# Two-layer trunk of gated, state-space, convolution and recurrent mixers with feed-forward blocks

A Trainium2 kernel in Tile, and a series of changes to it. Each change is traced through the code, then its result is given.

The kernel keeps activations as eight tiles of 128 by 1024 fp32 values and runs two mixer layers, each followed by a squared-ReLU feed-forward block whose two multiplications are each built from seven Winograd-style products. The operands of the weight products are split into a high and a low part, so each 128-row step of such a product is three matmuls that accumulate in a PSUM bank. Activations share the 34 slots of tag `s`, weights pass through tags `wr` and `wo`, and PSUM is divided into four `mm` and four `sm` banks. Generators in `self.steps` are advanced by `unit` to interleave vector work with matmuls. Tile derives the semaphores from the traced reads and writes, and gives a tile its slot at its first write.

## The inputs

The reference program's inputs, by name, type and shape:

~~~text
x: float32 [1, 1024, 1024]
even_w_in: float32 [1, 1024, 4624]
even_w_out: float32 [1, 2048, 1024]
ssd_conv_w: float32 [1, 4, 1536]
ssd_conv_b: float32 [1, 1536]
ssd_dt_bias: float32 [1, 16]
ssd_a_log: float32 [1, 16]
ssd_d: float32 [1, 16]
ssd_norm_g: float32 [1, 1024]
gmlp_ln_g: float32 [1, 1024]
gmlp_ln_b: float32 [1, 1024]
gmlp_w_s: float32 [1, 8, 128, 128]
gmlp_b_s: float32 [1, 8, 128]
odd_w_in: float32 [1, 1024, 6144]
odd_w_out: float32 [1, 2048, 1024]
conf_conv_w: float32 [1, 31, 1024]
conf_conv_b: float32 [1, 1024]
conf_ln_g: float32 [1, 1024]
conf_ln_b: float32 [1, 1024]
hgrn_lb_logits: float32 [1, 1024]
hgrn_norm_g: float32 [1, 1024]
mix_norm_g: float32 [2, 1024]
ffn_norm_g: float32 [2, 1024]
ffn_w1: float32 [2, 1024, 4096]
ffn_w2: float32 [2, 4096, 1024]
final_norm_g: float32 [1024]
~~~

## The kernel

This version passes the check below. Parts that the changes do not touch are left out, as marked.

~~~python
from collections import deque
import concourse.bass as bass
import concourse.tile as tile
from concourse import mybir
F32 = mybir.dt.float32
F32R = mybir.dt.float32r
BF16 = mybir.dt.bfloat16
U32 = mybir.dt.uint32
AF = mybir.ActivationFunctionType
ALU = mybir.AluOpType
PSUM = bass.MemoryType.PSUM
DRAM = bass.MemoryType.DRAM
P = 128
D = 1024
T = 1024
HALF = 512
NT = 8
EPS = 1e-5
FF = 4096
WB = 1040
VEC = [
    ("mixg0", 8), ("mixg1", 8), ("ffng0", 8), ("ffng1", 8), ("fing", 8),
# ... lines 23 to 25 left out
VOFF, NV = {}, 0
# ... lines 27 to 29 left out
def hs(half):
    return slice(half * HALF, (half + 1) * HALF)
HP = 500
SEGW = (slice(0, 512), slice(512, 768), slice(768, 1024))
SEGS = tuple(slice(i, i + 256) for i in range(0, 1024, 256))
def R(ap):
    return ap.bitcast(F32R)
def bcast_mid(ap, n):
    return ap.unsqueeze(1).broadcast_to([ap.shape[0], n, ap.shape[1]])
def bcast_last(ap, n):
    return ap.unsqueeze(2).broadcast_to([ap.shape[0], ap.shape[1], n])
class Trunk:
    def __init__(self, tc, a, out, nslots=34, nwr=3, nwh=4, nhs=7, nsq=2, nh2=10, nlow=3, stop=None):
# ... lines 43 to 46 left out
        self.steps = deque()
        self.lows = deque()
        self.bg = deque()
        self.part = 0
        self.uid = 0
        self.ngroups = 0
    def nm(self, s):
        self.uid += 1
        return f"{s}{self.uid}"
    def slot(self, name="s"):
        return self.sp.tile([P, 1024], F32, tag="s", name=self.nm(name))
    def mm_ps(self):
        return self.psA.tile([P, HALF], F32, tag="mm", name=self.nm("mm"))
    def sm_ps(self):
        return self.psB.tile([P, HALF], F32, tag="sm", name=self.nm("sm"))
    def small(self, shape, tag, bufs=2, dt=F32):
        if shape == [P, 256]:
            return self.kp.tile(shape, F32, tag="h2", bufs=self.nh2, name=self.nm(tag))
        if shape == [P, HALF] or shape[1:] == [4, P]:
            sq = tag == "sq"
            t = self.kp.tile([P, HALF], F32, tag=tag if sq else "hs", bufs=self.nsq if sq else self.nhs, name=self.nm(tag))
            return t if len(shape) == 2 else t.rearrange("p (a b) -> p a b", b=P)
        if shape == [P, P]:
            return self.kp.tile(shape, F32, tag="qs", bufs=14, name=self.nm(tag))
        return self.kp.tile(shape, dt, tag=tag, bufs=bufs, name=self.nm(tag))
    def v(self, name, i):
        o = VOFF[name] + i
        return self.vec[:, o:o + 1]
    def split(self, t, h, lo):
        self.nc.scalar.copy(R(h), t)
        return self.nc.vector.tensor_tensor(R(lo), t, h, ALU.subtract)
    def wop(self, name):
        return self.wp.tile([P, WB], F32, tag="wo", bufs=2 * self.nwh, name=self.nm(name))
    def wraw(self, src):
        t = self.wp.tile([P, WB], F32, tag="wr", bufs=self.nwr, name=self.nm("wr"))
        self.nc.sync.dma_start(t[:, :src.shape[1]], src)
        return t
    def wload(self, src, hp=HP):
        n = src.shape[1]
        t = self.wraw(src)
        h, lo = self.wop("wh"), self.wop("wl")
        with self.tc.high_priority(hp):
            self.split(t[:, :n], h[:, :n], lo[:, :n])
        return h, lo
    def unit(self, nsteps=1, nlow=0):
        self.part += nsteps
        while self.part >= 1:
            self.part -= 1
            while self.steps:
                try:
                    next(self.steps[0])
                    break
                except StopIteration:
                    self.steps.popleft()
            else:
                break
        for _ in range(nlow):
            if self.lows:
                self.lows.popleft()()
    def drain(self):
        while self.steps:
            for _ in self.steps.popleft():
                pass
    def drain_low(self):
        while self.lows:
            self.lows.popleft()()
    def dense(self, ps, w, acts, r, w0=0, ws=P, first=True, last=True):
        wh, wl = w
        n = len(acts)
        for k, (ah, al) in enumerate(acts):
            c = slice(w0 + k * ws, w0 + k * ws + P)
            mm = self.nc.tensor.matmul
            mm(ps, R(wh[:, c]), R(ah[:, r]), start=(first and k == 0), stop=False)
            mm(ps, R(wh[:, c]), R(al[:, r]), start=False, stop=False)
            mm(ps, R(wl[:, c]), R(ah[:, r]), start=False, stop=(last and k == n - 1))
    def dense_tok(self, ps, ws, acts, t, n):
        r = slice(t * P, (t + 1) * P)
        mm = self.nc.tensor.matmul
        for k, (ah, al) in enumerate(acts):
            wh, wl = ws[k // 4]
            c = slice((k % 4) * n, (k % 4) * n + n)
            mm(ps[:, :n], R(ah[:, r]), R(wh[:, c]), start=(k == 0), stop=False)
            mm(ps[:, :n], R(ah[:, r]), R(wl[:, c]), start=False, stop=False)
            mm(ps[:, :n], R(al[:, r]), R(wh[:, c]), start=False, stop=(k == len(acts) - 1))
    def lnexp(self, after):
        with self.tc.issue_after(after.ins):
            self.nc.scalar.preload_act_table_set("natural_log_exp_and_others")
    def rstd(self, src, out, scale, shape):
        nc = self.nc
        vv = self.small(shape, "rs_v%d" % shape[1])
        tt = self.small(shape, "rs_t%d" % shape[1])
        nc.vector.tensor_scalar(vv, src, scale, EPS, ALU.mult, ALU.add)
        nc.scalar.activation(tt, vv, AF.Ln)
        nc.scalar.activation(out, tt, AF.Exp, scale=-0.5)
        nc.scalar.activation(tt, out, AF.Square)
        nc.vector.tensor_tensor(tt, tt, vv, ALU.mult)
        nc.vector.tensor_scalar(tt, tt, -0.5, 1.5, ALU.mult, ALU.add)
        nc.vector.tensor_tensor(out, out, tt, ALU.mult)
    def psum_parts(self, acc, r):
        n = r.stop - r.start
        ps = self.sm_ps()[:, :n]
        self.nc.tensor.matmul(ps, self.ones, acc[:, r], start=True, stop=True)
        return ps
    def norm_start(self, X, g, split=True):
        return dict(X=X, g=g, acc=None, lo=[None] * NT, hi=[None] * NT, split=split)
    def norm_sq(self, st, i, r):
        nc = self.nc
        if st["acc"] is None:
            st["acc"] = self.slot("acc")
        if r.start not in st.setdefault("begun", set()):
            st["begun"].update(range(r.start, r.stop))
            nc.scalar.activation(st["acc"][:, r], st["X"][i][:, r], AF.Square)
        else:
            t = self.small([P, r.stop - r.start], "sq")
            self.sq = nc.scalar.activation(t, st["X"][i][:, r], AF.Square)
            nc.vector.tensor_tensor(st["acc"][:, r], st["acc"][:, r], t, ALU.add)
    def norm_fac(self, st, r):
        n = r.stop - r.start
        ps = self.psum_parts(st["acc"], r)
        rs = self.small([P, n], "rs")
        with self.tc.high_priority(self.hpr):
            self.rstd(ps, rs, 1.0 / D, [P, n])
        return rs
    def norm_tile(self, st, r, rs, i):
        nc, split = self.nc, st["split"]
        if st["lo"][i] is None:
            st["lo"][i] = self.slot("hl")
            if split:
                st["hi"][i] = self.slot("hh")
        lo = st["lo"][i][:, r]
        t = self.small([P, r.stop - r.start], "nt") if split else lo
        nc.vector.scalar_tensor_tensor(t, st["X"][i][:, r], self.v(st["g"], i), rs, ALU.mult, ALU.mult)
        if split:
            self.split(t, st["hi"][i][:, r], lo)
        else:
            nc.sync.dma_start(self.out[i][:, r], lo)
    def norm_fin(self, st, r):
        rs = self.norm_fac(st, r)
        for i in range(NT):
            self.norm_tile(st, r, rs, i)
    def scaled_split(self, x, g, h, lo):
        self.nc.scalar.activation(R(h), x, AF.Copy, scale=g)
        self.nc.vector.scalar_tensor_tensor(R(lo), x, g, h, ALU.mult, ALU.subtract)
    def norm_rows(self, st, square=False):
        for half in range(2):
            r = hs(half)
            ps = self.psum_parts(st["acc"], r)
            rs = st["acc"][:, r]
            self.rstd(ps, rs, 1.0 / D, [P, HALF])
            if square:
                self.nc.scalar.activation(rs, rs, AF.Square)
    def wino_start(self, X, g, spill):
        return dict(X=X, g=g, acc=None, spill=spill, ops={}, late=[])
    def wino_ops(self, st, r, k):
        nc, X, tt = self.nc, st["X"], self.nc.vector.tensor_tensor
        n = r.stop - r.start
        def op(name, src, q):
            if (name, k) not in st["ops"]:
                st["ops"][name, k] = self.slot(name)
            t = st["ops"][name, k]
            self.split(src, t[:, q], t[:, HALF + q.start:HALF + q.stop])
# ... lines 208 to 221 left out
        def late(name):
            if name == "T3":
                tt(y, z, y, ALU.subtract)
            op(name, {"T1": b11, "T3": y, "B22": z, "T4": b21}[name], q)
        st["late"].append(late)
    def acts(self, st):
        return list(zip(st["hi"], st["lo"]))
    def out_chunk(self, wsrc, acts, X, norm=None, fill=0, segs=(hs(0), hs(1))):
        nc = self.nc
        wino = norm is not None and "ops" in norm
        def one(w, ob, r):
            n = r.stop - r.start
            for oo in range(2):
                o = ob * 2 + oo
                ps = self.mm_ps()[:, :n]
                for j, ac in enumerate(acts):
                    self.dense(ps, w[j], ac, r, w0=oo * P, ws=256, first=(j == 0), last=(j == len(acts) - 1))
                with self.tc.high_priority(HP):
                    nc.vector.tensor_tensor(X[o][:, r], X[o][:, r], ps, ALU.add)
                    if norm is not None and not wino:
                        self.norm_sq(norm, o, r)
                if wino:
                    nc.scalar.dma_start(norm["spill"][o][:, r], X[o][:, r])
                    self.norm_sq(norm, o, r)
            self.unit(fill)
        if norm is None:
            for ob in range(4):
                w = [self.wload(src[ob]) for src in wsrc]
                one(w, ob, hs(0))
                one(w, ob, hs(1))
        else:
            ws = [[self.wload(src[ob]) for src in wsrc] for ob in range(4)]
            for j, r in enumerate(segs):
                for ob in (0, 2, 1, 3):
                    one(ws[ob], ob, r)
                    if wino and ob >= 2:
                        self.wino_ops(norm, r, 2 * ob - 4)
                        self.wino_ops(norm, r, 2 * ob - 3)
                    if not wino and j > 0 and ob == 2:
                        self.norm_fin(norm, segs[j - 1])
    def combine(self, w):
        n = w.shape[0]
        s = [self.dp.tile([n, P, T], F32, name=self.nm("ws")) for _ in range(4)]
        a11, a12, a21, a22 = (w[:, i] for i in range(4))
        add = dict(accum_op=ALU.add)
        for dst, src, kw in ((s[0], a21, {}), (s[1], a11, {}), (s[2], a11, {}), (s[3], a12, {}), (s[0], a22, add),
                             (s[1], s[0], add), (s[3], s[1], add), (s[2], a21, add)):
            for u in range(n):
                self.bg.append((dst[u], src[u], kw))
        self.wsum = s
    def background(self, ap, n):
        if not self.bg:
            return
        t = self.kp.tile([P, 1], F32, tag="gate", bufs=1, name=self.nm("gate"))
# ... lines 276 to 280 left out
    def ffn_in(self, l, st, hid, load):
        nc, ops, tt = self.nc, st["ops"], self.nc.vector.tensor_tensor
        w1, nhead = self.a["w1"][l], self.nhead
        L, H = slice(0, HALF), slice(HALF, 2 * HALF)
        def prod(ps, w, name, first, last):
            for k in range(4):
                b = ops[name, k]
                c = slice(k * P, k * P + P)
                cl = slice(HALF + k * P, HALF + k * P + P)
                mm = nc.tensor.matmul
                mm(ps, R(w[:, c]), R(b[:, L]), start=(first and k == 0), stop=False, skip_group_check=not first)
                mm(ps, R(w[:, c]), R(b[:, H]), start=False, stop=False, skip_group_check=not first)
                mm(ps, R(w[:, cl]), R(b[:, L]), start=False, stop=(last and k == 3), skip_group_check=not first)
        def weights():
            def op(src):
                t = self.wop("wq")
                with self.tc.high_priority(HP):
                    self.split(src, t[:, L], t[:, H])
                return t
            def comb(x, y, f):
                t = self.small([P, HALF], "ws")
                with self.tc.high_priority(HP):
                    tt(t, x, y, f)
                return t
# ... lines 305 to 322 left out
        def nextw(ahead=4):
            while len(wq) <= ahead:
                t = next(wsrc, None)
                if t is None:
                    break
                wq.append(t)
            return wq.popleft()
        def snap(ps):
            t = self.small([P, HALF], "snap")
            with self.tc.high_priority(HP):
                nc.scalar.copy(t, ps)
            return t
        def square(t, src=None):
            self.last_relu = nc.scalar.activation(t, t if src is None else src, AF.Relu)
            nc.scalar.activation(t, t, AF.Square)
        def put(name, u, src, eng=nc.scalar):
            eng.dma_start(hid[name][u // 2][:, u % 2 * HALF:u % 2 * HALF + HALF], src)
        def neg_sub(o, x, w):
            nc.vector.scalar_tensor_tensor(o, x, -1.0, w, ALU.mult, ALU.subtract)
        def unit(u, ws):
            pa, pb = self.mm_ps(), self.sm_ps()
            prod(pa, ws(), "B11", True, True)
            prod(pb, ws(), "B21", True, True)
            h0 = self.slot("hid")
            s1 = snap(pa)
            tt(h0[:, L], s1, pb, ALU.add)
            square(h0[:, L])
            put("B11", u, h0[:, L])
            yield
            prod(pa, ws(), "T2", False, True)
            s2 = snap(pa)
            pc = self.mm_ps()
            prod(pc, ws(), "T1", True, True)
            s5 = snap(pc)
            prod(pa, ws(), "T3", False, True)
            s3 = snap(pa)
            h1 = self.slot("hid")
            tt(h1[:, H], s3, s5, ALU.add)
            square(h1[:, H])
            put("B22", u, h1[:, H])
            prod(pc, ws(), "B22", False, True)
            tt(h0[:, H], s2, pc, ALU.add)
            square(h0[:, H])
            h2 = self.slot("hid")
            tt(h2[:, H], h0[:, L], h0[:, H], ALU.subtract)
            put("N1", u, h2[:, H], nc.gpsimd)
            neg_sub(h2[:, L], h2[:, H], h1[:, H])
            put("N2", u, h2[:, L], nc.gpsimd)
            tt(h0[:, H], h1[:, H], h0[:, H], ALU.subtract)
            put("T3", u, h0[:, H], nc.gpsimd)
            prod(pa, ws(), "T4", False, True)
            square(h1[:, L], pa)
            put("B21", u, h1[:, L])
            neg_sub(h2[:, L], h2[:, L], h1[:, L])
            put("N4", u, h2[:, L], nc.gpsimd)
# ... lines 378 to 393 left out
    def ffn(self, l, st, xd, norm_g):
        nc, tt = self.nc, self.nc.vector.tensor_tensor
        w2 = self.a["w2"][l]
        L, H = hs(0), hs(1)
        hid = {n: self.dp.tile([NT, P, T], F32, name=self.nm("hid")) for n in ("B11", "B21", "N2", "N1", "T3", "B22", "N4")}
        ws = self.wsum
        ready = {}
        def hload(name, m):
            t, hh, hl = self.slot("ft"), self.slot("fh"), self.slot("fl")
            nc.gpsimd.dma_start(t, hid[name][m])
            with self.tc.high_priority(HP):
                self.split(t, hh, hl)
            ready[name, m] = hh, hl
        def early(_):
            for m in range(4):
                hload("B11", m)
        self.ffn_in(l, st, hid, early)
        rs = st["acc"]
        X = [self.slot("x") for _ in range(NT)]
        box = {}
        def prod(ps, w, name, c, first, cols):
            mm = nc.tensor.matmul
            wh, wl = w
            for k in range(8):
                hh, hl = ready[name, c * 4 + k // 2]
                r = slice(k % 2 * HALF + cols.start, k % 2 * HALF + cols.stop)
                cw = slice(k * P, k * P + P)
                st_, sp_ = first and c == 0 and k == 0, (c == 1 or name == "N4") and k == 7
                out = ps[:, cols]
                part = cols.stop - cols.start < HALF
                mm(out, R(wh[:, cw]), R(hh[:, r]), start=st_, stop=part, skip_group_check=not first)
                mm(out, R(wh[:, cw]), R(hl[:, r]), start=False, stop=part, skip_group_check=not first)
                mm(out, R(wl[:, cw]), R(hh[:, r]), start=False, stop=part or sp_, skip_group_check=not first)
        def fin(i, r, ps, sign):
            x = X[i][:, r]
            t = self.small([P, r.stop - r.start], "xr")
            if ps is None:
                nc.sync.dma_start(t, xd[i][:, r])
            with self.tc.high_priority(HP):
                if ps is None:
                    tt(x, x, rs[:, r], ALU.mult)
                    tt(x, t, x, ALU.add if sign > 0 else ALU.subtract)
                else:
                    tt(t, ps, rs[:, r], ALU.mult)
                    tt(x, x, t, ALU.add if sign > 0 else ALU.subtract)
                self.norm_sq(box["norm"], i, r)
        def copy(x, ps):
            with self.tc.high_priority(HP):
                nc.scalar.copy(x, ps)
        def add(x, ps):
            with self.tc.high_priority(HP):
                tt(x, x, ps, ALU.add)
        pa, pc = [None] * 4, [None] * 4
        plan = (("B11", w2[:, 0]), ("B21", w2[:, 1]), ("N2", ws[1]), ("N1", ws[0]), ("T3", ws[2]), ("B22", ws[3]),
                ("N4", w2[:, 3]))
        order = [(n, c) for n in range(7) for c in range(2)]
        def ask(i):
            if i < len(order):
                n, c = order[i]
                for m in range(4 * c, 4 * c + 4):
                    if (plan[n][0], m) not in ready:
                        hload(plan[n][0], m)
        ask(0)
        for i, (n, c) in enumerate(order):
            name, wsrc = plan[n]
            ask(i + 1)
            if i == 2:
                box["norm"] = norm_g(X)
            if n == 5 and c == 0:
                for o in range(4, NT):
                    nc.sync.dma_start(X[o][:, L], xd[o][:, L])
            if n == 6 and c == 1:
                w = [self.wload(wsrc[2 * o + c]) for o in range(4)]
                for r in SEGS[:2]:
                    for o in range(4):
                        prod(pa[o], w[o], name, c, False, r)
                        fin(o + 4, r, pa[o][:, r], -1)
                    if r.start == 0:
                        self.norm_fin(box["norm"], r)
                continue
            for o in range(4):
                w = self.wload(wsrc[2 * o + c])
                if c == 0 and n == 0:
                    pa[o] = self.mm_ps()
                elif c == 0 and n in (1, 3):
                    pc[o] = self.sm_ps()
                ps = pc[o] if n in (1, 3, 5) else pa[o]
                prod(ps, w, name, c, n in (0, 1, 3), L)
                if (n, o) == (6, 1):
                    rsH = self.norm_fac(box["norm"], H)
                    for j in range(3):
                        self.norm_tile(box["norm"], H, rsH, j)
                if c == 0:
                    continue
                if n == 0:
                    copy(X[o][:, L], ps)
                elif n == 1:
                    add(X[o][:, L], ps)
                    fin(o, L, None, 1)
                elif n == 2:
                    copy(X[o][:, H], ps)
                elif n == 3:
                    copy(X[o + 4][:, H], ps)
                elif n == 4:
                    add(X[o + 4][:, H], ps)
                    fin(o + 4, H, None, -1)
                else:
                    add(X[o][:, H], ps)
                    fin(o, H, None, 1)
            if n == 6:
                for j in range(3, NT):
                    self.norm_tile(box["norm"], H, rsH, j)
            for m in range(4 * c, 4 * c + 4):
                del ready[name, m]
        return X, box["norm"]
    def dt_prep(self, after):
        nc = self.nc
# ... lines 511 to 513 left out
        al = self.kp.tile([P, 32], F32, tag="al", bufs=1, name="al")
        nc.sync.dma_start(al, self.a["dta"])
        v3 = lambda t: t.rearrange("p (c h) -> p c h", h=16)
        nc.vector.tensor_tensor(v3(dt), v3(self.dtraw), bcast_mid(al[:, :16], NT), ALU.add)
        nc.vector.tensor_scalar(t1, dt, 0.0, None, ALU.max)
        nc.vector.tensor_scalar(t2, dt, 0.0, None, ALU.min)
        nc.vector.tensor_tensor(t2, t2, t1, ALU.subtract)
        nc.scalar.activation(t2, t2, AF.Exp)
        nc.vector.tensor_scalar(t3, t2, 2.0, None, ALU.add)
# ... lines 523 to 531 left out
        ea = self.kp.tile([P, 16], F32, tag="ea", bufs=1, name="ea")
# ... lines 533 to 541 left out
        nc.vector.tensor_copy(acs, ps[:, :n])
        nc.vector.tensor_tensor(dd, pt[:, :n], acs, ALU.subtract)
        nc.scalar.activation(dd, dd, AF.Exp)
        nc.scalar.activation(cd, pt[:, :n], AF.Exp)
        nc.vector.tensor_tensor(dd, dd, dt, ALU.mult)
        pa = self.sm_ps()
        nc.tensor.transpose(pa[:, :P], acs, self.ident)
        at, et = f("at"), f("et")
        nc.vector.tensor_copy(at, pa[:, :P])
        nc.scalar.activation(et, pa[:, :P], AF.Exp)
        self.acs_d = self.dp.tile([P, P], F32, name="acs_d")
        self.dfs_d = self.dp.tile([P, P], F32, name="dfs_d")
        nc.sync.dma_start(self.acs_d, at)
        nc.sync.dma_start(self.dfs_d, et)
        self.dt, self.acs, self.cd, self.dtdte = dt, acs, cd, dd
    def load_x(self, X, seg, tiles=range(NT)):
        r = slice(seg * 256, seg * 256 + 256)
        for i in tiles:
            self.nc.sync.dma_start(X[i][:, r], self.a["xT"][i][:, r])
    def gmlp(self, st):
        nc, a = self.nc, self.a
        acts = self.acts(st)
        V = [self.slot("v") for _ in range(NT)]
        self.dtraw = self.small([P, P], "dtraw")
        mv = self.kp.tile([P, 16], F32, tag="mv", bufs=1, name="mv")
        rc = self.kp.tile([P, 8], F32, tag="rc", bufs=1, name="rc")
        rv = self.kp.tile([P, 8], F32, tag="rv", bufs=1, name="rv")
        def one(ws, q, t):
            ps = self.mm_ps()
            self.dense_tok(ps, ws, acts, t, 260)
            vq, rt = V[t][:, q * 256:(q + 1) * 256], rc[:, t:t + 1]
            dt = self.dtraw[:, t * 16:t * 16 + 16]
            if q < 2:
                nc.scalar.copy(vq, ps[:, :256])
            else:
                nc.scalar.activation(vq, ps[:, :256], AF.Gelu, scale=rt)
            nc.vector.tensor_copy(dt[:, q * 4:q * 4 + 4], ps[:, 256:260])
# ... lines 579 to 588 left out
        def lnorm(t0):
            var = mv.rearrange("p (t k) -> p t k", k=2)[:, t0:t0 + 4, 1]
            self.rstd(var, rv[:, t0:t0 + 4], 1.0, [P, 4])
            for t in range(t0, t0 + 4):
                nc.vector.tensor_scalar(V[t], V[t], mv[:, 2 * t:2 * t + 1], rv[:, t:t + 1], ALU.subtract, ALU.mult)
                nc.vector.tensor_tensor(V[t], V[t], ln[0], ALU.mult)
                nc.vector.tensor_tensor(V[t], V[t], ln[1], ALU.add)
        def first(r):
            for i in range(NT):
                self.scaled_split(st["X"][i][:, r], self.v(st["g"], i), st["hi"][i][:, r], st["lo"][i][:, r])
        def squares(r):
            for i in range(NT):
                self.norm_sq(st, i, r)
        def factors():
            ps = self.sm_ps()
            for t in range(NT):
                nc.tensor.matmul(ps[:, t:t + 1], st["acc"][:, t * P:t * P + P], self.ones[:, 0:1], start=True, stop=True)
            self.rstd(ps[:, :NT], rc, 1.0 / D, [P, NT])
        seg = lambda j: slice(256 * j, 256 * j + 256)
        wq = [[], []]
        for kh in range(2):
            wq[0].append(self.wload(a["wv"][0, kh], 1))
            self.load_x(st["X"], 0, range(4 * kh, 4 * kh + 4))
        first(seg(0))
        self.load_x(st["X"], 1)
        for kh in range(2):
            wq[1].append(self.wload(a["wv"][1, kh], 1))
        self.load_x(st["X"], 2)
        self.load_x(st["X"], 3)
        first(seg(1))
        for j in range(4):
            for q in range(2):
                for t in range(2 * j, 2 * j + 2):
                    one(wq[q], q, t)
            if j < 2:
                first(seg(j + 2))
            squares(seg(j))
        ln = self.slot("lng"), self.slot("lnb")
        nc.sync.dma_start(ln[0], a["lng"])
        nc.sync.dma_start(ln[1], a["lnb"])
        for q in range(2, 4):
            w = [self.wload(a["wv"][q, kh]) for kh in range(2)]
            if q == 2:
                self.lnexp(self.sq)
# ... lines 633 to 671 left out
    def conv4(self, b, st, dst):
        nc = self.nc
        cw = lambda k: self.v("cw", k * 12 + b)
        nc.vector.tensor_scalar(dst, st, cw(3), self.v("cb", b), ALU.mult, ALU.add)
        for k in range(3):
            s = 3 - k
            nc.vector.scalar_tensor_tensor(dst[:, s:], st[:, :T - s], cw(k), dst[:, s:], ALU.mult, ALU.add)
        nc.scalar.activation(dst, dst, AF.Silu)
    def xbc(self, b, acts, fill):
        nc = self.nc
        w = self.wload(self.a["wxbc"][b])
# ... lines 683 to 692 left out
    def ssd_chunks(self, g, Y, B, C):
# ... lines 694 to 697 left out
        def prep(c):
            r = slice(c * P, (c + 1) * P)
            hc = slice(c * 16 + g * 8, c * 16 + g * 8 + 8)
            A = self.slot("A")
# ... lines 702 to 774 left out
    def ssd(self, st, norm_g):
        nc, a = self.nc, self.a
        acts = self.acts(st)
        Y = [None] * NT
        hi, lo = [None] * NT, [None] * NT
        def xgroup(g, fill):
            B, C = self.xbc(8 + g, acts, fill), self.xbc(10 + g, acts, fill)
            for i in range(4 * g, 4 * g + 4):
                Y[i] = self.xbc(i, acts, fill)
            return B, C
        def gate(g, after):
            for i in range(4 * g, 4 * g + 4):
                zs = self.slot("zl")
                with self.tc.issue_after(after.ins):
                    nc.sync.dma_start(zs, self.zd[i])
                nc.vector.tensor_tensor(Y[i], Y[i], zs, ALU.mult)
                yield
        def group_norm(g):
            acc = self.slot("gacc")
            for i in range(4 * g, 4 * g + 4):
                for half in range(2):
                    r = hs(half)
                    if i % 4 == 0:
                        nc.scalar.activation(acc[:, r], Y[i][:, r], AF.Square)
                    else:
                        t = self.small([P, HALF], "sq")
                        sq = nc.scalar.activation(t, Y[i][:, r], AF.Square)
                        nc.vector.tensor_tensor(acc[:, r], acc[:, r], t, ALU.add)
                if i % 2 == 1:
                    yield
            self.lnexp(sq)
            for half in range(2):
                r = hs(half)
                ps = self.psum_parts(acc, r)
                rs = self.small([P, HALF], "rs", 2)
                self.rstd(ps, rs, 1.0 / 512.0, [P, HALF])
                for i in range(4 * g, 4 * g + 4):
                    nc.vector.scalar_tensor_tensor(Y[i][:, r], Y[i][:, r], self.v("ssdg", i), rs, ALU.mult, ALU.mult)
                    if i % 2 == 1:
                        yield
        def group_split(g):
            for i in range(4 * g, 4 * g + 4):
                hi[i], lo[i] = self.slot("yh"), self.slot("yl")
                self.split(Y[i], hi[i], lo[i])
            return list(zip(hi, lo))[4 * g:4 * g + 4]
        def zproj(i, fill):
            w = self.wload(a["wz"][i])
            zs = self.slot("zs")
            for half in range(2):
                ps = self.mm_ps()
                self.dense(ps, w, acts, hs(half))
                nc.vector.tensor_tensor(zs[:, hs(half)], ps, self.rows[:, hs(half)], ALU.mult)
                ev = nc.scalar.activation(zs[:, hs(half)], zs[:, hs(half)], AF.Silu)
                self.unit(fill)
            nc.sync.dma_start(self.zd[i], zs)
            self.background(zs, 3)
            return ev
        BC = xgroup(0, 0)
        self.steps.append(self.ssd_chunks(0, Y, *BC))
        for i in range(4):
            last = zproj(i, 1.5)
        BC = xgroup(1, 1)
        self.drain()
        self.steps.append(gate(0, self.last_evac))
        self.steps.append(group_norm(0))
        self.steps.append(self.ssd_chunks(1, Y, *BC))
        for i in range(4, 8):
            last = zproj(i, 1.5)
        self.steps.append(gate(1, last))
        self.steps.append(group_norm(1))
        X = [self.slot("x") for _ in range(NT)]
        norm = norm_g(X)
        def gmload(c):
            gm = []
            for g in range(4 * c, 4 * c + 4):
                t, gh, gl = self.slot("gt"), self.slot("gh"), self.slot("gl")
                with self.tc.issue_after(last.ins):
                    nc.sync.dma_start(t, self.gmd[g])
                self.split(t, gh, gl)
                gm.append((gh, gl))
            return gm
        gm = gmload(0)
        with self.tc.issue_after(last.ins):
            for o in range(NT):
                nc.sync.dma_start(X[o], a["xT"][o])
        self.lnexp(last)
        self.out_chunk([a["wog"][0]], [gm], X, fill=1.5)
        gm = gmload(1)
        self.out_chunk([a["wog"][1], a["wos"][0]], [gm, group_split(0)], X, fill=3)
        self.drain()
        self.out_chunk([a["wos"][1]], [group_split(1)], X, norm=norm, segs=SEGW)
        return X, norm
    def lower_bound(self):
        nc = self.nc
        o = VOFF["lbl"]
        lg = self.vec[:, o:o + 8]
        f = lambda n: self.kp.tile([P, 8], F32, tag=n, bufs=1, name=n)
        e, s, lb, t = f("lb_e"), f("lb_s"), f("lb"), f("lb_t")
        nc.vector.tensor_tensor(e, lg, lg, ALU.subtract)
        with self.tc.issue_after(self.last_relu.ins):
            nc.scalar.activation(e, e, AF.Exp)
# ... lines 876 to 881 left out
        nc.vector.tensor_scalar(e, lb, 0.0, 1e30, ALU.is_equal, ALU.mult)
        nc.vector.tensor_tensor(self.lb_nlog, e, t, ALU.subtract)
        nc.vector.tensor_scalar(t, lb, -1.0, 1.0, ALU.mult, ALU.add)
        nc.vector.tensor_scalar(t, t, 1e-18, None, ALU.max)
# ... lines 886 to 889 left out
    def conf_pair(self, i):
        nc = self.nc
        wa = self.wload(self.a["wca"][i])
        wg = self.wload(self.a["wcg"][i])
        st = self.slot("ag")
        return wa, wg, st
    def conf_half(self, i, ws, half, acts, fill=0, nlow=0, fin=None):
        nc = self.nc
        wa, wg, st = ws
        pa = self.mm_ps()
        self.dense(pa, wa, acts, hs(half))
        self.unit(fill, nlow)
        if fin is not None:
            self.norm_fin(fin, SEGS[1])
        pg = self.mm_ps()
        self.dense(pg, wg, acts, hs(half))
        sg = self.small([P, HALF], "sq")
        nc.scalar.activation(sg, pg, AF.Sigmoid)
        nc.vector.tensor_tensor(st[:, hs(half)], pa, sg, ALU.mult)
        self.background(st[:, hs(half)], 4)
        self.unit(fill, nlow)
    def conv31(self, i, st):
        nc = self.nc
        box = {}
        def tap(k):
            w = self.v("kw", (30 - k) * 8 + i)
            if k == 0:
                box["d"] = self.slot("cy")
                nc.vector.tensor_scalar(box["d"], st, w, self.v("kb", i), ALU.mult, ALU.add)
            else:
                d = box["d"][:, k:]
                nc.vector.scalar_tensor_tensor(d, st[:, :T - k], w, d, ALU.mult, ALU.add)
        def done():
            nc.sync.dma_start(self.cyd[i], box["d"])
            if i == 0:
                self.cacc = self.slot("cacc")
                nc.vector.tensor_copy(self.cacc, box["d"])
            else:
                nc.vector.tensor_tensor(self.cacc, self.cacc, box["d"], ALU.add)
# ... lines 929 to 931 left out
    def hgrn_proj(self, h, acts):
# ... lines 933 to 958 left out
        N = self.slot("hN")
# ... lines 960 to 988 left out
    def hgrn_core(self, h, hd):
# ... lines 990 to 1012 left out
        V = [self.slot("V"), self.slot("V")]
        vv = lambda n: V[n // 8][:, b(n % 8)]
        nc.vector.memset(vv(0), 0.0)
        Z = None
        for q8 in range(2):
# ... lines 1018 to 1022 left out
            for n in range(q8 * 8, min(q8 * 8 + 8, 15)):
# ... lines 1024 to 1030 left out
                Z = zn
# ... lines 1032 to 1037 left out
        for half in range(2):
            r = hs(half)
            ps = self.sm_ps()
            for c in range(4):
                p = half * 4 + c
                nc.tensor.matmul(ps[:, b(c)], at[half][:, b(c)], iv[:, b(p)], start=(c == 0), stop=False, skip_group_check=True)
            for n in range(half * 8, half * 8 + 8):
                pr = slice(64 * (n % 2), 64 * (n % 2) + 64)
                nc.tensor.matmul(ps[pr, b((n // 2) % 4)], qg[:, n * 64:(n + 1) * 64], vv(n), start=False, stop=True,
                                 skip_group_check=True)
            s2 = self.small([P, HALF], "s2")
            sq = nc.scalar.activation(s2, ps, AF.Square)
            nc.vector.tensor_tensor(o[:, r], ps, hd["sg"][:, r], ALU.mult)
            nc.vector.tensor_reduce(ss[:, half * 4:half * 4 + 4], s2.rearrange("p (c v) -> p c v", v=P),
                                    mybir.AxisListType.X, ALU.add)
            yield
        self.lnexp(sq)
        self.rstd(ss, rs, 1.0 / P, [P, 8])
        nc.vector.tensor_tensor(o3, o3, bcast_last(rs, P), ALU.mult)
        nc.gpsimd.dma_start(self.hgd[h], o)
        yield
    def hgrn_load(self, h, gate):
        nc = self.nc
        b = lambda n: slice(n * P, (n + 1) * P)
        o, yh, yl = self.slot("ol"), self.slot("hyh"), self.slot("hyl")
        with self.tc.issue_after(gate.ins):
            nc.gpsimd.dma_start(o, self.hgd[h])
        for half in range(2):
            r = hs(half)
            ps = self.sm_ps()
            for c in range(4):
                nc.tensor.transpose(ps[:, b(c)], o[:, b(half * 4 + c)], self.ident)
            with self.tc.high_priority(HP):
                self.scaled_split(ps, self.v("hng", h), yh[:, r], yl[:, r])
        return yh, yl
    def conf_centre(self, CY):
        nc = self.nc
        tt = nc.vector.tensor_tensor
        acc = self.cacc
        for half in range(2):
            r = hs(half)
            ps = self.psum_parts(acc, r)
            mu = self.small([P, HALF], "mu", 2)
            nc.scalar.activation(mu, ps, AF.Copy, scale=1.0 / D)
# ... lines 1082 to 1111 left out
    def odd(self, st, norm_g):
# ... lines 1113 to 1120 left out
        self.hgd = self.dp.tile([NT, P, T], F32, name="hgd")
# ... lines 1122 to 1136 left out
        X = [self.slot("x") for _ in range(NT)]
        gate = hd["last"]
        norm = norm_g(X)
        CH = [None] * NT
        CY = []
        HG = []
# ... lines 1143 to 1155 left out
        def rest():
            for h in range(4, 8):
                HG2.append(self.hgrn_load(h, gate))
                yield
# ... lines 1160 to 1163 left out
        HG = HG2
        def wait():
            yield
# ... lines 1167 to 1169 left out
        while CH[3] is None:
            self.unit(1)
        self.out_chunk([a["woc"][0]], [CH[:4]], X, fill=1)
        self.drain()
        self.out_chunk([a["woc"][1]], [CH[4:]], X, norm=norm, segs=SEGW)
        return X, norm
    def dump(self, X):
        for i in range(NT):
            self.nc.sync.dma_start(self.out[i], X[i])
    def build(self):
        tc, nc, a = self.tc, self.nc, self.a
        with tc.tile_pool(name="kp", bufs=1) as self.kp, tc.tile_pool(name="wp", bufs=1) as self.wp, \
                tc.tile_pool(name="sp", bufs=self.nslots) as self.sp, \
                tc.tile_pool(name="psA", bufs=4, space=PSUM) as self.psA, \
                tc.tile_pool(name="psB", bufs=4, space=PSUM) as self.psB, \
                tc.tile_pool(name="dp", bufs=1, space=DRAM) as self.dp:
            self.vec = self.kp.tile([P, NV], F32, name="vec")
            cm = self.kp.tile([P, 512], F32, name="cm")
            self.rmask = self.kp.tile([P, T], BF16, name="rmask")
            nc.gpsimd.memset(self.rmask, 1.0)
            nc.gpsimd.memset(self.rmask.rearrange("p (n c) -> p n c", c=64)[:, :, 0:1], 0.0)
            X = [self.slot("x") for _ in range(NT)]
            nc.scalar.dma_start(self.vec, a["vec"])
            nc.scalar.dma_start(cm, a["cmat"])
            self.ident, self.tri, self.ones = cm[:, 0:P], cm[:, P:2 * P], cm[:, 2 * P:3 * P]
            self.tri_u, self.blk_u = self.tri.bitcast(U32), cm[:, 3 * P:4 * P].bitcast(U32)
            self.xd = [self.dp.tile([NT, P, T], F32, name=f"xd{i}") for i in range(3)]
            self.zd = self.dp.tile([NT, P, T], F32, name="zd")
            self.cyd = self.dp.tile([NT, P, T], F32, name="cyd")
            self.gmd = self.dp.tile([NT, P, T], F32, name="gmd")
            st = self.norm_start(X, "mixg0")
            for i in range(NT):
                st["lo"][i], st["hi"][i] = self.slot("hl"), self.slot("hh")
            self.combine(a["w2"][0])
            self.gmlp(st)
            X, norm = self.ssd(st, lambda X: self.wino_start(X, "ffng0", self.xd[0]))
            if self.stop == 1:
                return self.dump(X)
            X, norm = self.ffn(0, norm, self.xd[0], lambda X: self.norm_start(X, "mixg1"))
            if self.stop == 2:
                return self.dump(X)
            for o in range(NT):
                nc.sync.dma_start(self.xd[1][o], X[o])
            self.combine(a["w2"][1])
            X, norm = self.odd(norm, lambda X: self.wino_start(X, "ffng1", self.xd[2]))
            if self.stop == 3:
                return self.dump(X)
            X, norm = self.ffn(1, norm, self.xd[2], lambda X: self.norm_start(X, "fing", False))
            self.norm_fin(norm, SEGS[1])
def layout(inputs):
    import numpy as np
    f = lambda n: np.asarray(inputs[n])
    def blocks(w):
        return np.ascontiguousarray(w.reshape(8, P, -1, P).transpose(2, 1, 0, 3)).reshape(-1, P, 1024)
    def kout(w, kt, cols):
        n = w.shape[0] // (kt * P)
        return np.ascontiguousarray(w.reshape(n, kt, P, 1024 // cols, cols).transpose(0, 3, 2, 1, 4)).reshape(
            n, 1024 // cols, P, kt * cols)
    def tok(ws):
        w = np.concatenate(ws, axis=1)
        n = w.shape[1]
        return np.ascontiguousarray(w.reshape(2, 4, P, n).transpose(0, 2, 1, 3)).reshape(2, P, 4 * n)
# ... lines 1232 to 1268 left out
    def quads(w):
        w = w.reshape(2, 8, 2, P, 2, 4, P)
        return np.ascontiguousarray(w.transpose(5, 0, 4, 2, 3, 1, 6)).reshape(8, 4, P, 1024)
    r["w2"] = np.stack([quads(f("ffn_w2")[l]) for l in range(2)])
    return r
def kernel(**inputs):
# ... lines 1275 to 1281 left out
    for name, a in layout(inputs).items():
        arrays[f"in_{name}_dram"] = a
        aps[name] = nc.dram_tensor(f"in_{name}_dram", a.shape, _mybir.dt.from_np(a.dtype), kind="ExternalInput").ap()
    out = nc.dram_tensor("out_0_dram", (NT, P, T), F32, kind="ExternalOutput").ap()
# ... lines 1286 to 1291 left out
~~~

## The check

Each version is built for the chip and then run in the instruction-level simulator with its race detector on. The run must end, and the outputs must be finite and agree with the reference within bounds. A version can fail by a data race (a PSUM bank conflict among them), a semaphore race, a deadlock, NaN or inf, wrong values, a read of memory that it has not written, or a refusal by the build. The simulator fills memory that was never written with NaN and refuses most reads of bytes that still belong to an earlier tile. Tile gives a tile its slot at its first write; tiles of one tag take their slots in the order in which the code first writes them, while other ready work may be reordered; a deadlock over slots is found when the kernel is built.

## Change 1, to the kernel above

~~~diff
--- before.py
+++ after.py
@@ -47,7 +47,6 @@
         self.steps = deque()
         self.lows = deque()
         self.bg = deque()
-        self.part = 0
         self.uid = 0
         self.ngroups = 0
     def nm(self, s):
@@ -89,9 +88,7 @@
             self.split(t[:, :n], h[:, :n], lo[:, :n])
         return h, lo
     def unit(self, nsteps=1, nlow=0):
-        self.part += nsteps
-        while self.part >= 1:
-            self.part -= 1
+        for _ in range(nsteps):
             while self.steps:
                 try:
                     next(self.steps[0])
@@ -459,9 +456,6 @@
             ask(i + 1)
             if i == 2:
                 box["norm"] = norm_g(X)
-            if n == 5 and c == 0:
-                for o in range(4, NT):
-                    nc.sync.dma_start(X[o][:, L], xd[o][:, L])
             if n == 6 and c == 1:
                 w = [self.wload(wsrc[2 * o + c]) for o in range(4)]
                 for r in SEGS[:2]:
@@ -798,11 +792,10 @@
                         nc.scalar.activation(acc[:, r], Y[i][:, r], AF.Square)
                     else:
                         t = self.small([P, HALF], "sq")
-                        sq = nc.scalar.activation(t, Y[i][:, r], AF.Square)
+                        nc.scalar.activation(t, Y[i][:, r], AF.Square)
                         nc.vector.tensor_tensor(acc[:, r], acc[:, r], t, ALU.add)
-                if i % 2 == 1:
-                    yield
-            self.lnexp(sq)
+            yield
+            yield
             for half in range(2):
                 r = hs(half)
                 ps = self.psum_parts(acc, r)
@@ -810,8 +803,7 @@
                 self.rstd(ps, rs, 1.0 / 512.0, [P, HALF])
                 for i in range(4 * g, 4 * g + 4):
                     nc.vector.scalar_tensor_tensor(Y[i][:, r], Y[i][:, r], self.v("ssdg", i), rs, ALU.mult, ALU.mult)
-                    if i % 2 == 1:
-                        yield
+            yield
         def group_split(g):
             for i in range(4 * g, 4 * g + 4):
                 hi[i], lo[i] = self.slot("yh"), self.slot("yl")
@@ -832,14 +824,14 @@
         BC = xgroup(0, 0)
         self.steps.append(self.ssd_chunks(0, Y, *BC))
         for i in range(4):
-            last = zproj(i, 1.5)
+            last = zproj(i, 2)
         BC = xgroup(1, 1)
         self.drain()
         self.steps.append(gate(0, self.last_evac))
         self.steps.append(group_norm(0))
         self.steps.append(self.ssd_chunks(1, Y, *BC))
         for i in range(4, 8):
-            last = zproj(i, 1.5)
+            last = zproj(i, 2)
         self.steps.append(gate(1, last))
         self.steps.append(group_norm(1))
         X = [self.slot("x") for _ in range(NT)]
@@ -858,7 +850,7 @@
             for o in range(NT):
                 nc.sync.dma_start(X[o], a["xT"][o])
         self.lnexp(last)
-        self.out_chunk([a["wog"][0]], [gm], X, fill=1.5)
+        self.out_chunk([a["wog"][0]], [gm], X, fill=1)
         gm = gmload(1)
         self.out_chunk([a["wog"][1], a["wos"][0]], [gm, group_split(0)], X, fill=3)
         self.drain()
@@ -1054,14 +1046,14 @@
         self.lnexp(sq)
         self.rstd(ss, rs, 1.0 / P, [P, 8])
         nc.vector.tensor_tensor(o3, o3, bcast_last(rs, P), ALU.mult)
-        nc.gpsimd.dma_start(self.hgd[h], o)
+        nc.sync.dma_start(self.hgd[h], o)
         yield
     def hgrn_load(self, h, gate):
         nc = self.nc
         b = lambda n: slice(n * P, (n + 1) * P)
         o, yh, yl = self.slot("ol"), self.slot("hyh"), self.slot("hyl")
         with self.tc.issue_after(gate.ins):
-            nc.gpsimd.dma_start(o, self.hgd[h])
+            nc.sync.dma_start(o, self.hgd[h])
         for half in range(2):
             r = hs(half)
             ps = self.sm_ps()
~~~

The change drops the load of `xd` into `X[4..7][:, L]`, makes `unit` count whole steps, regroups the yields of `group_norm` without its `lnexp`, and moves the `hgd` transfers to `nc.sync`. Two things are to be checked: whether `X[o][:, L]` is written before `fin` reads it with `ps` given, and whether every step count that reaches `range(nsteps)` is an integer.

When `ps` is given, `fin` runs `tt(t, ps, rs[:, r], ALU.mult)` and then `tt(x, x, t, ALU.add if sign > 0 else ALU.subtract)`, so `x` is an input. The only such call is `fin(o + 4, r, pa[o][:, r], -1)` over `SEGS[:2]`, which reads columns 0 to 511 of `X[4]` to `X[7]`. The earlier writers of these four tiles are `copy(X[o + 4][:, H], ps)`, `add(X[o + 4][:, H], ps)` and `fin(o + 4, H, None, -1)`, all in columns 512 to 1023. The deleted DMA was the one writer of the `L` half ahead of the read.

The printed step counts are 2 in `zproj`, 0 and 1 in `xgroup`, 0, 1 and 3 in `out_chunk`, and 1 in `self.unit(1)`. All three printed uses of 1.5 are gone, so `range(nsteps)` accepts each of these while the kernel is traced.

The simulation therefore arrives at `X[4][:, 0:256]`, whose bytes still belong to an earlier tile of tag `s`, and the read is refused. A chip would lose the residual there.

Verdict: it reads memory that it has not written, or goes out of bounds.

Result: the version read memory that it had not written, or went out of bounds.

~~~text
RuntimeError: Attempt to read data for sbuf tensor x1265_8456 (id: 971) accessed memory that's potentially conflicting with
  - fl1410_9231 (line 56, 
~~~

## Change 2, to the kernel above

~~~diff
--- before.py
+++ after.py
@@ -47,7 +47,6 @@
         self.steps = deque()
         self.lows = deque()
         self.bg = deque()
-        self.part = 0
         self.uid = 0
         self.ngroups = 0
     def nm(self, s):
@@ -89,9 +88,7 @@
             self.split(t[:, :n], h[:, :n], lo[:, :n])
         return h, lo
     def unit(self, nsteps=1, nlow=0):
-        self.part += nsteps
-        while self.part >= 1:
-            self.part -= 1
+        for _ in range(nsteps):
             while self.steps:
                 try:
                     next(self.steps[0])
@@ -427,15 +424,13 @@
         def fin(i, r, ps, sign):
             x = X[i][:, r]
             t = self.small([P, r.stop - r.start], "xr")
-            if ps is None:
-                nc.sync.dma_start(t, xd[i][:, r])
+            nc.sync.dma_start(t, xd[i][:, r])
             with self.tc.high_priority(HP):
-                if ps is None:
+                if ps is not None:
+                    tt(x, ps, rs[:, r], ALU.mult)
+                else:
                     tt(x, x, rs[:, r], ALU.mult)
-                    tt(x, t, x, ALU.add if sign > 0 else ALU.subtract)
-                else:
-                    tt(t, ps, rs[:, r], ALU.mult)
-                    tt(x, x, t, ALU.add if sign > 0 else ALU.subtract)
+                tt(x, t, x, ALU.add if sign > 0 else ALU.subtract)
                 self.norm_sq(box["norm"], i, r)
         def copy(x, ps):
             with self.tc.high_priority(HP):
@@ -459,9 +454,6 @@
             ask(i + 1)
             if i == 2:
                 box["norm"] = norm_g(X)
-            if n == 5 and c == 0:
-                for o in range(4, NT):
-                    nc.sync.dma_start(X[o][:, L], xd[o][:, L])
             if n == 6 and c == 1:
                 w = [self.wload(wsrc[2 * o + c]) for o in range(4)]
                 for r in SEGS[:2]:
@@ -798,11 +790,10 @@
                         nc.scalar.activation(acc[:, r], Y[i][:, r], AF.Square)
                     else:
                         t = self.small([P, HALF], "sq")
-                        sq = nc.scalar.activation(t, Y[i][:, r], AF.Square)
+                        nc.scalar.activation(t, Y[i][:, r], AF.Square)
                         nc.vector.tensor_tensor(acc[:, r], acc[:, r], t, ALU.add)
-                if i % 2 == 1:
-                    yield
-            self.lnexp(sq)
+            yield
+            yield
             for half in range(2):
                 r = hs(half)
                 ps = self.psum_parts(acc, r)
@@ -810,8 +801,7 @@
                 self.rstd(ps, rs, 1.0 / 512.0, [P, HALF])
                 for i in range(4 * g, 4 * g + 4):
                     nc.vector.scalar_tensor_tensor(Y[i][:, r], Y[i][:, r], self.v("ssdg", i), rs, ALU.mult, ALU.mult)
-                    if i % 2 == 1:
-                        yield
+            yield
         def group_split(g):
             for i in range(4 * g, 4 * g + 4):
                 hi[i], lo[i] = self.slot("yh"), self.slot("yl")
@@ -832,14 +822,14 @@
         BC = xgroup(0, 0)
         self.steps.append(self.ssd_chunks(0, Y, *BC))
         for i in range(4):
-            last = zproj(i, 1.5)
+            last = zproj(i, 2)
         BC = xgroup(1, 1)
         self.drain()
         self.steps.append(gate(0, self.last_evac))
         self.steps.append(group_norm(0))
         self.steps.append(self.ssd_chunks(1, Y, *BC))
         for i in range(4, 8):
-            last = zproj(i, 1.5)
+            last = zproj(i, 2)
         self.steps.append(gate(1, last))
         self.steps.append(group_norm(1))
         X = [self.slot("x") for _ in range(NT)]
@@ -858,7 +848,7 @@
             for o in range(NT):
                 nc.sync.dma_start(X[o], a["xT"][o])
         self.lnexp(last)
-        self.out_chunk([a["wog"][0]], [gm], X, fill=1.5)
+        self.out_chunk([a["wog"][0]], [gm], X, fill=1)
         gm = gmload(1)
         self.out_chunk([a["wog"][1], a["wos"][0]], [gm, group_split(0)], X, fill=3)
         self.drain()
@@ -901,7 +891,7 @@
         self.unit(fill, nlow)
         if fin is not None:
             self.norm_fin(fin, SEGS[1])
-        pg = self.mm_ps()
+        pg = self.mm_ps() if fin is None else self.sm_ps()
         self.dense(pg, wg, acts, hs(half))
         sg = self.small([P, HALF], "sq")
         nc.scalar.activation(sg, pg, AF.Sigmoid)
@@ -1054,14 +1044,14 @@
         self.lnexp(sq)
         self.rstd(ss, rs, 1.0 / P, [P, 8])
         nc.vector.tensor_tensor(o3, o3, bcast_last(rs, P), ALU.mult)
-        nc.gpsimd.dma_start(self.hgd[h], o)
+        (nc.gpsimd if h < 6 else nc.sync).dma_start(self.hgd[h], o)
         yield
     def hgrn_load(self, h, gate):
         nc = self.nc
         b = lambda n: slice(n * P, (n + 1) * P)
         o, yh, yl = self.slot("ol"), self.slot("hyh"), self.slot("hyl")
         with self.tc.issue_after(gate.ins):
-            nc.gpsimd.dma_start(o, self.hgd[h])
+            nc.sync.dma_start(o, self.hgd[h])
         for half in range(2):
             r = hs(half)
             ps = self.sm_ps()
~~~

The change makes `fin` load `xd` into `t` in every case in place of the preload, counts whole steps in `unit`, regroups `group_norm`, takes `pg` from `sm_ps` when `fin` is given, and moves `hgd` transfers. Two things are to be checked: whether `fin` writes each part of `x` before reading it, and whether `psB` has a slot for `pg` beside the tile of `norm_fin`.

With `ps` given, `fin` now runs `tt(x, ps, rs[:, r], ALU.mult)`, which writes all of `x` from `pa[o]` and `rs`. Only then does `tt(x, t, x, ALU.add if sign > 0 else ALU.subtract)` read it, with `t` filled from `xd[i][:, r]`. With `ps` absent, `x` was written just before: `copy` and `add` cover `X[0..3][:, L]` at `n` 0 and 1, `X[0..3][:, H]` at 2 and 5, and `X[4..7][:, H]` at 3 and 4. Each part is written before it is read, and the removed preload has no reader left.

`psB` has `bufs=4`. In `norm_fin`, `psum_parts` takes one `sm` tile, whose only reader is `nc.vector.tensor_scalar(vv, src, scale, EPS, ALU.mult, ALU.add)`. That instruction needs nothing from `pg`. `pg` takes a second tile and is read by `nc.scalar.activation(sg, pg, AF.Sigmoid)`, while `pa` stays in `psA`. No step runs between the two requests, because `unit` is called before `norm_fin` and after the sigmoid. Neither tile waits for the other, and the `sm` tile printed in `hgrn_core` is read by the square and the multiply before its `yield`.

The printed step counts are integers. The last four `zproj` calls, ahead of `group_split(0)`, advance 16 steps, which covers the four of `gate(0)` and the three of `group_norm(0)`. `hgd` is a `dp` tile, so Tile orders its store before its load on any queue.

Verdict: it passes the check.

Result: the version passed the check.

## Change 3, to the kernel above

~~~diff
--- before.py
+++ after.py
@@ -468,8 +468,7 @@
                     for o in range(4):
                         prod(pa[o], w[o], name, c, False, r)
                         fin(o + 4, r, pa[o][:, r], -1)
-                    if r.start == 0:
-                        self.norm_fin(box["norm"], r)
+                self.norm_fin(box["norm"], SEGS[0])
                 continue
             for o in range(4):
                 w = self.wload(wsrc[2 * o + c])
@@ -554,10 +553,10 @@
         nc.sync.dma_start(self.acs_d, at)
         nc.sync.dma_start(self.dfs_d, et)
         self.dt, self.acs, self.cd, self.dtdte = dt, acs, cd, dd
-    def load_x(self, X, seg, tiles=range(NT)):
+    def load_x(self, X, seg, tiles=range(NT), eng=None):
         r = slice(seg * 256, seg * 256 + 256)
         for i in tiles:
-            self.nc.sync.dma_start(X[i][:, r], self.a["xT"][i][:, r])
+            (eng or self.nc.sync).dma_start(X[i][:, r], self.a["xT"][i][:, r])
     def gmlp(self, st):
         nc, a = self.nc, self.a
         acts = self.acts(st)
@@ -608,9 +607,11 @@
         wq = [[], []]
         for kh in range(2):
             wq[0].append(self.wload(a["wv"][0, kh], 1))
-            self.load_x(st["X"], 0, range(4 * kh, 4 * kh + 4))
+            self.load_x(st["X"], 0, range(4 * kh, 4 * kh + 4), nc.sync if kh == 0 else nc.scalar)
         first(seg(0))
         self.load_x(st["X"], 1)
+        nc.sync.dma_start(self.vec[:, 16:], a["vec"][:, 16:])
+        nc.sync.dma_start(self.cm, a["cmat"])
         for kh in range(2):
             wq[1].append(self.wload(a["wv"][1, kh], 1))
         self.load_x(st["X"], 2)
@@ -849,7 +850,7 @@
             for g in range(4 * c, 4 * c + 4):
                 t, gh, gl = self.slot("gt"), self.slot("gh"), self.slot("gl")
                 with self.tc.issue_after(last.ins):
-                    nc.sync.dma_start(t, self.gmd[g])
+                    nc.gpsimd.dma_start(t, self.gmd[g])
                 self.split(t, gh, gl)
                 gm.append((gh, gl))
             return gm
@@ -896,12 +897,12 @@
     def conf_half(self, i, ws, half, acts, fill=0, nlow=0, fin=None):
         nc = self.nc
         wa, wg, st = ws
-        pa = self.mm_ps()
+        pa = self.mm_ps() if fin is None else self.sm_ps()
         self.dense(pa, wa, acts, hs(half))
         self.unit(fill, nlow)
         if fin is not None:
             self.norm_fin(fin, SEGS[1])
-        pg = self.mm_ps()
+        pg = self.mm_ps() if fin is None else self.sm_ps()
         self.dense(pg, wg, acts, hs(half))
         sg = self.small([P, HALF], "sq")
         nc.scalar.activation(sg, pg, AF.Sigmoid)
@@ -1054,7 +1055,7 @@
         self.lnexp(sq)
         self.rstd(ss, rs, 1.0 / P, [P, 8])
         nc.vector.tensor_tensor(o3, o3, bcast_last(rs, P), ALU.mult)
-        nc.gpsimd.dma_start(self.hgd[h], o)
+        (nc.gpsimd if h < 6 else nc.sync).dma_start(self.hgd[h], o)
         yield
     def hgrn_load(self, h, gate):
         nc = self.nc
@@ -1184,13 +1185,12 @@
                 tc.tile_pool(name="psB", bufs=4, space=PSUM) as self.psB, \
                 tc.tile_pool(name="dp", bufs=1, space=DRAM) as self.dp:
             self.vec = self.kp.tile([P, NV], F32, name="vec")
-            cm = self.kp.tile([P, 512], F32, name="cm")
+            cm = self.cm = self.kp.tile([P, 512], F32, name="cm")
             self.rmask = self.kp.tile([P, T], BF16, name="rmask")
             nc.gpsimd.memset(self.rmask, 1.0)
             nc.gpsimd.memset(self.rmask.rearrange("p (n c) -> p n c", c=64)[:, :, 0:1], 0.0)
             X = [self.slot("x") for _ in range(NT)]
-            nc.scalar.dma_start(self.vec, a["vec"])
-            nc.scalar.dma_start(cm, a["cmat"])
+            nc.scalar.dma_start(self.vec[:, :16], a["vec"][:, :16])
             self.ident, self.tri, self.ones = cm[:, 0:P], cm[:, P:2 * P], cm[:, 2 * P:3 * P]
             self.tri_u, self.blk_u = self.tri.bitcast(U32), cm[:, 3 * P:4 * P].bitcast(U32)
             self.xd = [self.dp.tile([NT, P, T], F32, name=f"xd{i}") for i in range(3)]
~~~

The change splits and delays the loads of `vec` and `cm`, moves several DMAs to other queues, calls `norm_fin` after both segments in `ffn`, and takes `pa` and `pg` from `sm_ps` when `fin` is given. Two things are to be checked: whether every read of `vec[:, 16:]` and `cm` follows its load, and whether `psB` slots suffice while `pa` is held across `unit` and `norm_fin`.

Before the two new DMAs, `gmlp` issues `wload`, `load_x` and `first(seg(0))`. Of these only `first` reads `vec`, through `self.v(st["g"], i)` with `"mixg0"`. `VEC` opens with `("mixg0", 8), ("mixg1", 8)`, so those columns lie in the `vec[:, :16]` loaded by `build`. The line that sets `self.ident, self.tri, self.ones` only makes views of `cm`. The matmuls on `self.ones`, in `factors`, `psum_parts` and `dt_prep`, are traced after `nc.sync.dma_start(self.cm, a["cmat"])`, and Tile makes each later reader wait for that DMA.

In `conf_half` with `fin`, `pa` holds one of the four `psB` banks until the multiply by `sg`, which follows `pg`. `norm_fin` takes a second bank. It is freed by the first `tensor_scalar` of `rstd`, which needs neither `pa` nor `pg`. `pg` takes a third, so three of four suffice even if all are live together. A step run by `unit` finds three banks beside `pa`; the tile printed in `hgrn_core` is read by the square and the multiply before its `yield`.

The later `norm_fin(box["norm"], SEGS[0])` reads columns already finished. The moved DMAs still read and write tiles that Tile tracks, such as `gmd` and `hgd`, so their dependencies hold on any queue.

Verdict: it passes the check.

Result: the version passed the check.

## Change 4, on top of change 2

~~~diff
--- before.py
+++ after.py
@@ -146,6 +146,12 @@
         return ps
     def norm_start(self, X, g, split=True):
         return dict(X=X, g=g, acc=None, lo=[None] * NT, hi=[None] * NT, split=split)
+    def norm_out(self, st):
+        for i in range(NT):
+            if st["lo"][i] is None:
+                st["lo"][i] = self.slot("hl")
+                if st["split"]:
+                    st["hi"][i] = self.slot("hh")
     def norm_sq(self, st, i, r):
         nc = self.nc
         if st["acc"] is None:
@@ -157,30 +163,23 @@
             t = self.small([P, r.stop - r.start], "sq")
             self.sq = nc.scalar.activation(t, st["X"][i][:, r], AF.Square)
             nc.vector.tensor_tensor(st["acc"][:, r], st["acc"][:, r], t, ALU.add)
-    def norm_fac(self, st, r):
+    def norm_fin(self, st, r, ps=None):
+        nc, split = self.nc, st["split"]
         n = r.stop - r.start
-        ps = self.psum_parts(st["acc"], r)
+        self.norm_out(st)
+        if ps is None:
+            ps = self.psum_parts(st["acc"], r)
         rs = self.small([P, n], "rs")
         with self.tc.high_priority(self.hpr):
             self.rstd(ps, rs, 1.0 / D, [P, n])
-        return rs
-    def norm_tile(self, st, r, rs, i):
-        nc, split = self.nc, st["split"]
-        if st["lo"][i] is None:
-            st["lo"][i] = self.slot("hl")
+        for i in range(NT):
+            lo = st["lo"][i][:, r]
+            t = self.small([P, n], "nt") if split else lo
+            nc.vector.scalar_tensor_tensor(t, st["X"][i][:, r], self.v(st["g"], i), rs, ALU.mult, ALU.mult)
             if split:
-                st["hi"][i] = self.slot("hh")
-        lo = st["lo"][i][:, r]
-        t = self.small([P, r.stop - r.start], "nt") if split else lo
-        nc.vector.scalar_tensor_tensor(t, st["X"][i][:, r], self.v(st["g"], i), rs, ALU.mult, ALU.mult)
-        if split:
-            self.split(t, st["hi"][i][:, r], lo)
-        else:
-            nc.sync.dma_start(self.out[i][:, r], lo)
-    def norm_fin(self, st, r):
-        rs = self.norm_fac(st, r)
-        for i in range(NT):
-            self.norm_tile(st, r, rs, i)
+                self.split(t, st["hi"][i][:, r], lo)
+            else:
+                nc.sync.dma_start(self.out[i][:, r], lo)
     def scaled_split(self, x, g, h, lo):
         self.nc.scalar.activation(R(h), x, AF.Copy, scale=g)
         self.nc.vector.scalar_tensor_tensor(R(lo), x, g, h, ALU.mult, ALU.subtract)
@@ -415,12 +414,11 @@
                 hh, hl = ready[name, c * 4 + k // 2]
                 r = slice(k % 2 * HALF + cols.start, k % 2 * HALF + cols.stop)
                 cw = slice(k * P, k * P + P)
-                st_, sp_ = first and c == 0 and k == 0, (c == 1 or name == "N4") and k == 7
+                st_, sp_ = first and c == 0 and k == 0, c == 1 and k == 7
                 out = ps[:, cols]
-                part = cols.stop - cols.start < HALF
-                mm(out, R(wh[:, cw]), R(hh[:, r]), start=st_, stop=part, skip_group_check=not first)
-                mm(out, R(wh[:, cw]), R(hl[:, r]), start=False, stop=part, skip_group_check=not first)
-                mm(out, R(wl[:, cw]), R(hh[:, r]), start=False, stop=part or sp_, skip_group_check=not first)
+                mm(out, R(wh[:, cw]), R(hh[:, r]), start=st_, stop=False, skip_group_check=not st_)
+                mm(out, R(wh[:, cw]), R(hl[:, r]), start=False, stop=False, skip_group_check=True)
+                mm(out, R(wl[:, cw]), R(hh[:, r]), start=False, stop=sp_, skip_group_check=True)
         def fin(i, r, ps, sign):
             x = X[i][:, r]
             t = self.small([P, r.stop - r.start], "xr")
@@ -471,10 +469,6 @@
                     pc[o] = self.sm_ps()
                 ps = pc[o] if n in (1, 3, 5) else pa[o]
                 prod(ps, w, name, c, n in (0, 1, 3), L)
-                if (n, o) == (6, 1):
-                    rsH = self.norm_fac(box["norm"], H)
-                    for j in range(3):
-                        self.norm_tile(box["norm"], H, rsH, j)
                 if c == 0:
                     continue
                 if n == 0:
@@ -492,9 +486,8 @@
                 else:
                     add(X[o][:, H], ps)
                     fin(o, H, None, 1)
-            if n == 6:
-                for j in range(3, NT):
-                    self.norm_tile(box["norm"], H, rsH, j)
+            if n == 5 and c == 1:
+                self.norm_fin(box["norm"], H)
             for m in range(4 * c, 4 * c + 4):
                 del ready[name, m]
         return X, box["norm"]
@@ -891,7 +884,7 @@
         self.unit(fill, nlow)
         if fin is not None:
             self.norm_fin(fin, SEGS[1])
-        pg = self.mm_ps() if fin is None else self.sm_ps()
+        pg = self.mm_ps()
         self.dense(pg, wg, acts, hs(half))
         sg = self.small([P, HALF], "sq")
         nc.scalar.activation(sg, pg, AF.Sigmoid)
@@ -1044,7 +1037,7 @@
         self.lnexp(sq)
         self.rstd(ss, rs, 1.0 / P, [P, 8])
         nc.vector.tensor_tensor(o3, o3, bcast_last(rs, P), ALU.mult)
-        (nc.gpsimd if h < 6 else nc.sync).dma_start(self.hgd[h], o)
+        nc.sync.dma_start(self.hgd[h], o)
         yield
     def hgrn_load(self, h, gate):
         nc = self.nc
@@ -1188,8 +1181,7 @@
             self.cyd = self.dp.tile([NT, P, T], F32, name="cyd")
             self.gmd = self.dp.tile([NT, P, T], F32, name="gmd")
             st = self.norm_start(X, "mixg0")
-            for i in range(NT):
-                st["lo"][i], st["hi"][i] = self.slot("hl"), self.slot("hh")
+            self.norm_out(st)
             self.combine(a["w2"][0])
             self.gmlp(st)
             X, norm = self.ssd(st, lambda X: self.wino_start(X, "ffng0", self.xd[0]))
~~~

The change merges `norm_fac` and `norm_tile` into `norm_fin`, allocates all outputs through `norm_out`, runs the `H` norm after `n == 5`, alters the matmul flags in `prod`, and returns `pg` to `mm_ps`. Two things are to be checked: whether the flags in `prod` leave `pa` correctly accumulated and readable per segment, and whether tag `s` has slots for `norm_out` before the remaining `hload` tiles of `N4`.

`start=st_` stays true only for `first and c == 0 and k == 0`, so `pa[o]` is opened once at `n == 0`, and `N2`, `T3` and `N4` add to it. Only `stop` and `skip_group_check` differ. The PSUM page of the Trainium skill says that on hardware `last_mm` has no observable effect and that a synchronised read inside a group is allowed, so on a chip `fin` may read each segment.

Tag `s` has 34 slots. Eight `X` tiles, `rs` and the new norm's `acc` hold 10. At `n == 5`, `norm_fin(box["norm"], H)` now first writes 16 `hl` and `hh` tiles, ahead of the `ask(i + 1)` that loads `N4` for `m` 4 to 7: 26 are held. Once the `c == 0` products free `m` 0 to 3, loads 4, 5 and 6 keep six, and `m` 7 needs `ft`, `fh` and `fl` together: 26 + 6 + 3 = 35.

So `fl` waits. `ft` is freed by the subtraction that writes `fl`. The `N4` pairs are freed by the `c == 1` products, each of which reads that `fl` at `k` 6. The other 26 wait for `fin`, norms and the next mixer, all behind those products, which also pin all eight `wo` slots. The circle is closed.

Verdict: it deadlocks.

Result: the version deadlocked.

~~~text
DeadlockException: Deadlock detected!
Tile wh1691_10867 (needed by I-10869, InstTensorCopy from kernel.py::75) is waiting for a slot of tag 'wo' of pool 'wp' (bufs=8); all of that tag's slots are held by wh1645_10511, wh1648_10517, wh1651_10523, wh1654_10529, wl1646_10512, wl1649_10518, wl1652_10524, wl1655_10530.
Tile wr1700_10884 (needed by I-10885, InstDMACopy from kernel.py::81) is waiting for a slot of tag 'wr' of pool 'wp' (bufs=3); all of that tag's slots are held by wr1690_10865, wr1693_10871, wr1697_10878.
[cut]
~~~
